# A change to a kernel

A Trainium2 kernel in Tile. Each change is traced through the code before it is run; then its result is given, and at the end why.

## The inputs

From the reference program:

~~~python
D_MODEL = 1024
BATCH = 1
SEQ = 256
DEPTH = 2
CHUNK = 64
LEFT_CHUNKS = 8
BAND_CHUNKS = LEFT_CHUNKS + 1
BAND = BAND_CHUNKS * CHUNK
HEAD_DIM = 64
MIX_WIDTH = D_MODEL
RWKV_WIDTH = MIX_WIDTH // 2
ATT_WIDTH = MIX_WIDTH - RWKV_WIDTH
RWKV_HEADS = RWKV_WIDTH // HEAD_DIM
ATT_HEADS = ATT_WIDTH // HEAD_DIM
DECAY_LORA = 64
AAA_LORA = 64
GATE_LORA = 128
RWKV_COLS = 3 * RWKV_WIDTH + DECAY_LORA + AAA_LORA + GATE_LORA
IN_COLS = RWKV_COLS + 3 * ATT_WIDTH
MAX_REL = 2 * CHUNK
CONV_WIDTH = 31
D_FF = 4 * D_MODEL
NORM_EPS = 1e-6
LN_EPS = 1e-5
GN_EPS = 64e-5
N_MIXERS = 2
A_HEADS = 8
A_DK = 128
A_DV = 128
A_CONV = 5
A_W = A_HEADS * A_DK
A_VW = A_HEADS * A_DV
A_CONV_CH = 2 * A_W + A_VW
A_IN = 2 * A_W + 2 * A_VW + 4 * A_HEADS
B_HEADS = 4
B_DK = 128
B_DV = 256
B_RANK = 16
B_TAU = 16.0
B_KW = B_HEADS * B_DK
B_VW = B_HEADS * B_DV
B_IN = 2 * B_KW + 2 * B_VW + 2 * B_RANK
D_FF_2 = 4 * D_MODEL
DEEPNORM_ALPHA = (2 * DEPTH) ** 0.25
RMS_EPS = 1e-6
F32 = jnp.float32
def setup_inputs(seed=0):
    out = dict(first_inputs(seed))
    for name, value in second_inputs(seed + 1).items():
        if name != "x":
            out[name + "_2"] = value
    return out
def setup_inputs(seed=0):
    import zlib
    import numpy as np
    out = dict(_drawn_inputs(seed))
    spreads = {}
    factors = {'l0_a0': 2.901,
     'l0_k_k': 3.347,
     'l0_lnx_b': 5.583,
     'l1_pw1_b': 5.181,
     'l1_dw_b': 3.132,
     'l1_ln_b': 6.219,
     'l1_pw2_b': 4.07,
     'a_norm_g_2': 8.0,
     'b_gate_b_2': 5.339,
     'b_norm_g_2': 8.0}
    for name, (base, spread) in spreads.items():
        noise = np.random.default_rng([zlib.crc32(name.encode()), seed]).standard_normal(out[name].shape)
        drawn = base * np.exp(spread * noise) if base else spread * noise
        out[name] = __import__('jax').numpy.asarray(drawn.astype(out[name].dtype))
    for name, factor in factors.items():
        out[name] = (out[name] * factor).astype(out[name].dtype)
    return out
~~~

## The kernel

This version passes the check below. Parts that the changes do not touch are left out, as marked.

~~~python
import math
from contextlib import ExitStack
from itertools import chain, islice
import numpy as np
import concourse.bass as bass
import concourse.tile as tile
from concourse import mybir
from concourse._compat import with_exitstack
F32 = mybir.dt.float32
F32R = mybir.dt.float32r
BF16 = mybir.dt.bfloat16
U8 = mybir.dt.uint8
# ... lines 13 to 15 left out
AX = mybir.AxisListType
P = 128
D = 1024
S = 256
KB = D // P
# ... lines 21 to 76 left out
class Kern:
    BUFS = {"s8": 10, "s4": 9, "s2": 7, "h2": 5, "s1": 5, "sm": 10, "raw": 5, "wh": 4, "wl": 4, "ps": 4, "acc": 4}
    def __init__(self, ctx, tc, T):
        self.ctx, self.tc, self.T = ctx, tc, T
# ... lines 81 to 87 left out
        self.side = iter(())
        self.first = self.next_first = self.scaled = self.next_g = None
        self.held = ExitStack()
        self.todo = []
# ... lines 92 to 99 left out
        nc, T = self.nc, self.T
# ... lines 101 to 112 left out
        nc, T = self.nc, self.T
# ... lines 114 to 120 left out
    def t(self, shape, tag, dt=F32):
        self.uid += 1
        p = self.rp if tag in ("raw", "wh", "wl") else self.pp if tag in ("ps", "acc") else self.sp
        return p.tile(list(shape), dt, tag=tag, name=f"{tag}_{self.uid}", bufs=self.BUFS[tag])
    def ps(self, shape=(P, 2, S), tag="ps"):
        return self.t(shape, tag)
# ... lines 127 to 131 left out
    def weave(*gens):
        gens = list(gens)
        while gens:
            for g in list(gens):
                if next(g, 0) == 0:
                    gens.remove(g)
                yield
    @staticmethod
    def stagger(*gens):
        gens, on = list(gens), []
        while gens or on:
            on += gens[:1]
            del gens[:1]
            for g in list(on):
                if next(g, 0) == 0:
                    on.remove(g)
                yield
# ... lines 149 to 152 left out
        for _ in self.side:
            pass
    def mm(self, *a, **k):
        self.nc.tensor.matmul(*a, skip_group_check=True, **k)
# ... lines 157 to 166 left out
        (V or nc.vector).tensor_tensor(lo, raw, hi.bitcast(F32), op=ALU.subtract)
# ... lines 168 to 176 left out
    def wcols(self, w, *c0, **k):
        n = 256 // len(c0)
        return [self.wload(*(w[h * 512:(h + 1) * 512, c:c + n].rearrange("(kb p) f -> p kb f", p=P) for c in c0),
                           **k) for h in range(2)]
# ... lines 181 to 184 left out
    def colpiece_steps(self, ps, cur, xs, tok=False):
# ... lines 186 to 198 left out
        for _ in self.colpiece_steps(*a, **k):
            pass
    def gemm_steps(self, w, starts, xs, evac, tok=(), nxt=None, pre=None):
# ... lines 202 to 222 left out
        for _ in self.gemm_steps(*a, **k):
            pass
    def row_group(self, acc, wd, a, o, k, start, stop, tok):
        for n, (wi, xi) in enumerate(self.PASSES):
# ... lines 227 to 233 left out
            self.mm(out, l, r, start=start and k == 0 and n == 0 and (tok or o % 2 == 0), stop=stop and k == 1 and n == 2)
    def rowpiece(self, acc, wd, a, first, tok):
        for k in range(2):
            for o in range(4 if tok else 8):
                self.row_group(acc, wd, a, o, k, first, False, tok)
    def rows_end(self, acc, pieces, evac, tok):
        one = lambda i, o: [self.row_group(acc, *pieces[i], o, k, False, i == 1, tok) for k in range(2)]
        if not tok:
            for o in range(8):
                one(0, o)
            for o in range(8):
                one(1, o)
                if o % 2:
                    evac(o // 2, acc[o // 2])
            return
        for o in range(4):
            for i in range(2):
                one(i, o)
            evac(o, self.flat(acc[o]))
    def ahead(self):
        self.first = self.next_first and self.next_first()
    def early_weights(self, w, c0s):
        ts = []
        for c0 in c0s:
            t = self.t([P, KB, S], "s8")
            for h in range(2):
                self.nc.sync.dma_start(t[:, 4 * h:4 * h + 4, :], w[h * 512:(h + 1) * 512, c0:c0 + 256]
# ... lines 261 to 280 stand in the diff
    def pair(self):
        return (self.t([P, KB, S], "s8", F32R), self.t([P, KB, S], "s8", F32R))
    def triple(self):
        return (*self.pair(), self.t([P, KB, S], "s8"))
    def bc(self, a, n=2):
        return a[:, None, :].to_broadcast([P, n, a.shape[-1]])
    def rsqrt(self, v, shape, mul=None, eps=None, out=None, V=None):
        V = V or self.nc.vector
        y, t = self.t(shape, "sm") if out is None else out, self.t(shape, "sm")
        if mul is not None:
            a = self.t(shape, "sm")
# ... lines 292 to 294 left out
        for _ in range(3):
# ... lines 296 to 300 left out
    def rsqrt_cols(self, v, V):
        n = v.shape[1]
        y, t = self.t([P, n], "sm"), self.t([P, n], "sm")
# ... lines 304 to 313 left out
        ps = self.ps([P, S])
        self.mm(ps, self.ones, dg, start=True, stop=True)
# ... lines 316 to 323 left out
    def scale_pair(self, x, g, j):
# ... lines 325 to 332 left out
        for kb in (2 * j, 2 * j + 1):
# ... lines 334 to 338 left out
        def square():
            sq = self.t([P, 2, S], "s2") if j else self.squares
# ... lines 341 to 347 left out
    def rms_prep(self, x, g):
# ... lines 349 to 354 left out
        self.todo = []
        xs, sq = self.scaled, self.squares
# ... lines 357 to 359 left out
        def stats():
            ms = self.ps([P, 2])
            self.feat_sums(ms, sq, 0, True)
# ... lines 363 to 368 left out
    def mlp(self, xs, first, up, down, evac, tok, rstd=None, pre=()):
        nc = self.nc
        acc = [self.ps(tag="acc") for _ in range(4)]
# ... lines 372 to 374 left out
        def act(n, ps):
            r = self.t([P, 2, S], "h2")
# ... lines 377 to 380 left out
            a = [self.t([P, 2, S], "s2", F32R) for _ in range(2)]
            self.split(*a, r)
            return a
        def down_piece():
            n = pend[0][0]
            self.rowpiece(acc, *pend.pop(0)[1], n == 0, tok)
        todo = []
# ... lines 388 to 394 stand in the diff
            ps = self.ps()
            todo.append(ps)
            self.colpiece(ps, wu, xs)
            if i < len(pre):
                pre[i]()
            if i + 1 < NP:
                wu = self.wcols(up, (i + 1) * 256)
# ... lines 402 to 405 left out
            for n, ps in enumerate(todo, i + 1 - len(todo)):
# ... lines 407 to 409 left out
                pend.append([n, (n, a) if n == NP - 3 else rows(n, a)])
            todo = []
        self.ahead()
        self.rows_end(acc, [p[1] for p in pend], evac, tok)
    def ffn_pre(self, x, g, up, down):
        nc = self.nc
        wu = self.wcols(up, 0)
        xs, rstd, _, stats = self.rms_prep(x, g)
        out = self.t([P, KB, S], "s8")
        def evac(j, ps):
# ... lines 420 to 430 left out
    def to_feat(self, x, c, xs, j):
# ... lines 432 to 438 left out
        return lambda V: V.tensor_tensor(l, f, h.bitcast(F32), op=ALU.subtract)
    def norm_tail(self, v, xs, add, stat, norm):
        V = InOrder(self.tc, self.nc.vector)
# ... lines 442 to 448 left out
        def finish(c, j):
            fins[c](halves[j])
            low.append(end(c, j))
        def evac(o, ps):
            c, hf = o // 2, o % 2
            add(V, c, halves[hf], ps)
# ... lines 455 to 460 stand in the diff
            if o == 3:
                for f in low:
                    f and f(V)
                self.hold(V.last)
        return evac
    def ln_tail(self, x, gname, bname, feat=True):
        v = self.t([P, 2, D], "s8")
        g, b = self.row(gname, D, self.RSQRT_SCALE), self.row(bname, D)
        xs = self.triple() if feat else None
# ... lines 470 to 472 left out
        def stat(V, c, hf):
            if hf == 0:
                st[c] = self.t([P, 2, 6], "sm")
            V.bn_stats(st[c][:, hf, :], v[:, c, hf * 512:(hf + 1) * 512])
        def norm(V, c):
            mv = self.t([P, 2], "sm")
# ... lines 479 to 481 left out
            def fin(s):
                V.scalar_tensor_tensor(v[:, c, s], v[:, c, s], mv[:, 0:1], g[:, s], ALU.subtract, ALU.mult)
                return V.scalar_tensor_tensor(v[:, c, s], v[:, c, s], rs, b[:, s], ALU.mult, ALU.add)
# ... lines 485 to 491 stand in the diff
    def ffn_final(self, x, g, up, down, gf, feat=True):
        nc = self.nc
        wu = self.wcols(up, 0)
        xs, rstd, _, stats = self.rms_prep(x, g)
        v = self.t([P, 2, D], "s8")
# ... lines 497 to 507 left out
        def stat(V, c, hf):
            if hf == 0:
                ss[c] = self.t([P, 2], "sm")
            sq = self.t([P, 512], "s2")
            nc.scalar.activation(sq, v[:, c, hf * 512:(hf + 1) * 512], AF.Square, accum_out=ss[c][:, hf:hf + 1])
        def norm(V, c):
            sc = self.t([P, 1], "sm")
# ... lines 515 to 518 left out
        evac = self.norm_tail(v, out, add, stat, norm)
# ... lines 520 to 524 left out
    def invert_diag(self, na, up, res, t2="s2", t1="s1"):
        nc = self.nc
        V, A, G = nc.vector, nc.scalar, nc.gpsimd
# ... lines 528 to 568 left out
    def invert_merge(self, na, up, res, t2="s2", t1="s1"):
        nc = self.nc
        V, A, G = nc.vector, nc.scalar, nc.gpsimd
# ... lines 572 to 576 left out
        v1p = self.ps([P, U, 32], tag="acc")
# ... lines 578 to 583 left out
        dtp = self.ps([P, U, 32], tag="acc")
# ... lines 585 to 605 left out
                vp = self.ps([P, 8, w], tag="acc")
# ... lines 607 to 614 left out
                dt = self.ps([P, 8, w], tag="acc")
# ... lines 616 to 619 left out
                    dn = self.ps([P, 8, w], tag="acc")
# ... lines 621 to 631 left out
    def flat(a):
        return a.rearrange("p a b -> p (a b)")
    def invert(self, na, up):
        res = []
# ... lines 636 to 638 left out
    def layer0_mixer(self, x):
        nc, T = self.nc, self.T
        V, A, G = nc.vector, nc.scalar, nc.gpsimd
        ident = self.ident
        W = T["l0_w_in"]
        order = [12, 4, 6, 14, 16, 18, 20, 22, 24, 0, 2, 8, 10]
        w0 = self.wcols(W, order[0] * P)
        self.late_consts()
        xs, rstd, rcol, stats = self.rms_prep(x, "l0_norm_mix")
# ... lines 648 to 666 left out
        def evac(i, ps):
# ... lines 668 to 690 left out
        def upto(n):
            while done[0] < n:
                next(proj, None)
                yield
        v8 = lambda z: z.rearrange("p h (c t) -> p (h c) t", t=P)
        h2 = lambda hb: slice(2 * hb, 2 * hb + 2)
        half = lambda h: slice(64 * (h % 2), 64 * (h % 2) + 64)
        b8 = lambda z: z[:, :, None].to_broadcast([P, 8, 64])
        heads3 = lambda z: z.rearrange("p (h d) -> p h d", d=64)
        mats, E, cols = {}, {}, {}
        def chain1():
# ... lines 702 to 707 left out
                    ps = self.ps(tag="acc")
# ... lines 709 to 723 left out
            ss = self.ps([P, 2, 8], tag="acc")
            for hb in range(4):
                sq = self.t([P, S], "s1")
# ... lines 727 to 745 left out
            cs = self.t([P, 4], "sm")
# ... lines 747 to 751 left out
            ar = self.t([P, 2, 8, P], "s8")
# ... lines 753 to 757 left out
            for hb in range(4):
# ... lines 759 to 763 left out
                for i in range(2):
                    hp, h = half(i), 2 * hb + i
                    ps = self.ps([P, 2, P], tag="acc")
                    for ch in range(2):
                        self.mm(ps[:, ch, :], be[hp, 2 * hb + ch, :], ar[hp, 0, 2 * hb + ch, :], start=True, stop=True)
# ... lines 769 to 775 left out
            ka = self.t([P, 8, P], "s4")
            mats.update(ka=ka)
            V.tensor_tensor(ka, k8, e2, op=ALU.mult)
            yield 2
        def scores0():
            K0 = self.t([P, 2, 8, P], "s8")
            mats["K0"] = K0
            ka, ar = mats["ka"], mats["ar"]
            for ch in range(2):
                for hb in range(4):
                    for i in range(2):
                        h = 2 * hb + i
                        ps = self.ps([P, P])
                        self.mm(ps, ka[half(h), 2 * hb + ch, :], ar[half(h), 0, 2 * hb + ch, :], start=True, stop=True)
                        V.tensor_tensor(K0[:, ch, h, :], ps, self.su, op=ALU.mult)
                    yield
        def token_v():
            v = rkv[2]
            vt = self.t([P, 2, 512], "s4")
            mats["vt"] = vt
            for ch in range(2):
                ps = self.ps([P, 512])
                for hb in range(4):
                    nc.tensor.transpose(ps[:, hb * P:(hb + 1) * P], v[:, hb, ch * P:(ch + 1) * P], ident)
                A.activation(vt[:, ch, :], ps, AF.Copy)
                yield
            for n in ("be", "ka"):
                ps = self.ps([P, 512])
                for hb in range(4):
                    nc.tensor.transpose(ps[:, hb * P:(hb + 1) * P], mats[n][:, 2 * hb, :], ident)
                t = self.t([P, 8, 64], "s2")
                if n == "be":
                    V.scalar_tensor_tensor(t, heads3(ps), -1.0, b8(cols["nn"][:, 0, :]), ALU.mult, ALU.mult)
                else:
                    A.activation(t, heads3(ps), AF.Copy)
                mats[n + "t"] = t
                yield
        def scores1():
            r = rkv[0]
            ar, be, ka = mats["ar"], mats["be"], mats["ka"]
            V.tensor_tensor(ar[:, 1], v8(r), E["e13"][:, :, 1:P + 1], op=ALU.mult)
            K1, B1 = (self.t([P, 2, 8, P], "s8") for _ in range(2))
            mats.update(K1=K1, B1=B1)
            yield
            for ch in range(2):
                for h in range(8):
                    hp, c8 = half(h), 2 * (h // 2) + ch
                    ps = self.ps([P, 2, P])
                    self.mm(ps[:, 0, :], ka[hp, c8, :], ar[hp, 1, c8, :], start=True, stop=True)
                    self.mm(ps[:, 1, :], be[hp, c8, :], ar[hp, 1, c8, :], start=True, stop=True)
                    V.tensor_tensor(K1[:, ch, h, :], ps[:, 0, :], self.triu, op=ALU.mult)
                    V.scalar_tensor_tensor(B1[:, ch, h, :], ps[:, 1, :], cols["nn"][:, ch, h:h + 1], self.ntriu,
                                           ALU.mult, ALU.mult)
                    yield
            mats["scores"] = True
        def gate():
            vt, r = mats["vt"], rkv[0]
            for hb in range(4):
                V.scalar_tensor_tensor(r[:, hb, :], r[:, hb, :], self.col("l0_r_k", hb), k[:, hb, :],
                                       ALU.mult, ALU.mult)
            gt, bv = (self.t([P, 2, 512], "s4") for _ in range(2))
            wr, br = self.row("l0_lnx_w", 512), self.row("l0_lnx_b", 512)
            bs = self.ps([P, 2, 8])
            for hb in range(4):
                for ch in range(2):
                    self.mm(bs[:, ch, 2 * hb:2 * hb + 2], r[:, hb, ch * P:(ch + 1) * P], self.head2,
                            start=True, stop=True)
            yield
            bcol = self.t([P, 2, 8], "sm")
            A.activation(bcol, bs, AF.Copy)
            for ch in range(2):
                ps = self.ps([P, 512])
                self.mm(ps, lo2[:, 1, ch * P:(ch + 1) * P], lora[:, 1, :], start=True, stop=True)
                V.tensor_tensor(heads3(bv[:, ch, :]), heads3(vt[:, ch, :]), b8(bcol[:, ch, :]), op=ALU.mult)
                V.tensor_tensor(bv[:, ch, :], bv[:, ch, :], br, op=ALU.add)
                V.scalar_tensor_tensor(bv[:, ch, :], ps, 0.5, bv[:, ch, :], ALU.mult, ALU.mult)
                V.scalar_tensor_tensor(gt[:, ch, :], ps, 0.5, wr, ALU.mult, ALU.mult)
                yield
            mats["gate"] = gt, bv
        ya = []
        def heads():
            yah = self.t([P, 2, 4, S], "s8", F32R)
            ya.extend(yah[:, i] for i in range(2))
            q_, k_, va = att
            parts = (slice(0, 1), slice(1, 3))
            for hb in range(4):
                hh = [half(i) for i in range(2)]
                sc, sp_, mx, sm, tp = ([None, None] for _ in range(5))
                for i, hp in enumerate(hh):
                    sc[i] = self.t([P, 3, P], "s2")
                    h = 2 * hb + i
                    nc.scalar.dma_start(sc[i], T["bias"][:, h * 3 * P:(h + 1) * 3 * P]
# ... lines 868 to 873 left out
                for i in range(2):
                    V.scalar_tensor_tensor(sc[i], sp_[i], 0.125, sc[i], ALU.mult, ALU.add)
                    mx[i], sm[i] = self.t([P, 2], "sm"), self.t([P, 2], "sm")
                    for n, sl in enumerate(parts):
                        V.tensor_reduce(mx[i][:, n:n + 1], sc[i][:, sl, :], AX.XY, ALU.max)
                    V.tensor_scalar(mx[i], mx[i], -1.0, None, ALU.mult)
                    for n, sl in enumerate(parts):
                        A.activation(sc[i][:, sl, :], sc[i][:, sl, :], AF.Exp, bias=mx[i][:, n:n + 1],
                                     accum_out=sm[i][:, n:n + 1])
                yield
                for i in range(2):
                    V.reciprocal(sm[i], sm[i])
                    V.tensor_scalar(sc[i][:, 0, :], sc[i][:, 0, :], sm[i][:, 0:1], None, ALU.mult)
                    A.activation(sc[i][:, 1:3, :], sc[i][:, 1:3, :], AF.Copy, scale=sm[i][:, 1:2])
# ... lines 888 to 895 left out
                for i, hp in enumerate(hh):
# ... lines 897 to 900 left out
                    self.mm(op[hp, 0, P:S], va[:, 1, hs], sc[i][:, 2, :], start=False, stop=True)
                A.activation(ya[0][:, hb, :], op[:, 0, :], AF.Copy)
                V.tensor_tensor(ya[1][:, hb, :], op[:, 0, :], ya[0][:, hb, :].bitcast(F32), op=ALU.subtract)
                yield
        out = []
        def w_out(hf, ys):
# ... lines 907 to 910 left out
            for j in range(4):
# ... lines 912 to 915 left out
                for f in range(2):
                    for n, (wi, xi) in enumerate(self.PASSES):
                        for kb in range(4):
                            self.mm(ps[:, f, :], cur[wi][:, kb, f * P:(f + 1) * P], ys[xi][:, kb, :],
# ... lines 920 to 924 left out
                    self.scale_pair(out[0], self.next_g, j)
        def attend():
            out.append(self.t([P, KB, S], "s8"))
            nc.scalar.dma_start(out[0], T["xT"].rearrange("(kb p) t -> p kb t", p=P))
            yield from w_out(1, ya)
        def recur():
            vt, ar, XT = mats["vt"], mats["ar"], res[0]
            N0 = self.t([P, 4, 64], "s1")
            U = []
            for ch in range(2):
                R = self.t([P, 8, 64], "h2")
                R4 = R.rearrange("p (h i) d -> p i h d", i=2)
                rps = [self.ps([P, 4, 64], tag="acc") for _ in range(2)]
                for i in range(2):
                    for hb in range(4):
                        h = 2 * hb + i
                        self.mm(rps[i][:, hb, :], mats["K0"][:, ch, h, :], vt[:, ch, h * 64:(h + 1) * 64],
                                start=True, stop=ch == 0)
                        if ch:
                            self.mm(rps[i][:, hb, :], ar[half(i), 0, 2 * hb + ch, :], N0[half(i), hb, :],
# ... lines 945 to 947 left out
                up = self.ps([P, 8, 64], tag="acc")
                for h in range(8):
                    self.mm(up[:, h, :], XT[:, 8 * ch + h, :], R[:, h, :], start=True, stop=True)
                U.append(self.t([P, 8, 64], "h2"))
                A.activation(U[ch], up, AF.Copy)
                yield
                if ch == 0:
                    np_ = self.ps([P, 4, 64], tag="acc")
                    for h in range(8):
                        o = np_[half(h), h // 2, :]
                        self.mm(o, mats["kat"][:, h, :], vt[:, ch, h * 64:(h + 1) * 64], start=True, stop=False)
                        self.mm(o, mats["bet"][:, h, :], U[0][:, h, :], start=False, stop=True)
                    V.tensor_tensor(N0, np_, cols["cs"][:, :, None].to_broadcast([P, 4, 64]), op=ALU.mult)
                    yield
            while "gate" not in mats:
                yield
            gt, bv = mats["gate"]
            ys = []
            for ch in range(2):
                y = self.t([P, 8, 64], "h2")
                ys.append(y)
                y4 = y.rearrange("p (h i) d -> p i h d", i=2)
                yps = [self.ps([P, 4, 64], tag="acc") for _ in range(2)]
                for i in range(2):
                    for hb in range(4):
                        h = 2 * hb + i
                        o = yps[i][:, hb, :]
                        self.mm(o, mats["K1"][:, ch, h, :], vt[:, ch, h * 64:(h + 1) * 64], start=True, stop=False)
                        if ch:
                            self.mm(o, ar[half(i), 1, 2 * hb + ch, :], N0[half(i), hb, :], start=False, stop=False)
                        self.mm(o, mats["B1"][:, ch, h, :], U[ch][:, h, :], start=False, stop=True)
                    A.activation(y4[:, i], yps[i], AF.Copy)
                yield
            for ch, y in enumerate(ys):
                mu = self.t([P, 8], "sm")
                V.tensor_reduce(mu, y, AX.X, ALU.add)
                V.tensor_scalar(mu, mu, 1.0 / 64, None, ALU.mult)
                V.tensor_tensor(y, y, b8(mu), op=ALU.subtract)
                yield
                sq = self.t([P, 8, 64], "h2")
                A.activation(sq, y, AF.Square)
                s2 = self.t([P, 8], "sm")
                V.tensor_reduce(s2, sq, AX.X, ALU.add)
                yield
                rs, _ = self.rsqrt(s2, [P, 8], 1.0 / 64, 64e-5)
                yield
                V.tensor_tensor(y, y, b8(rs), op=ALU.mult)
                yf = y.rearrange("p h d -> p (h d)")
                V.tensor_tensor(yf, yf, gt[:, ch, :], op=ALU.mult)
                V.tensor_tensor(yf, yf, bv[:, ch, :], op=ALU.add)
                yield 2
                tp = self.ps([P, 4, P], tag="acc")
                for hb in range(4):
                    nc.tensor.transpose(tp[:, hb, :], yf[:, hb * P:(hb + 1) * P], ident)
                cs_ = slice(ch * P, (ch + 1) * P)
                A.activation(yr[0][:, :, cs_], tp, AF.Copy)
                V.tensor_tensor(yr[1][:, :, cs_], tp, yr[0][:, :, cs_].bitcast(F32), op=ALU.subtract)
        res = []
        for _ in upto(3):
            pass
        self.side = upto(9)
        self.main(chain1())
        na = [mats["NA"][:, ch] for ch in range(2)]
        self.side = chain(self.side, scores0(), self.weave(upto(13), heads()), token_v(), scores1(), gate(), attend())
        self.main(self.invert_diag(na, (True, True), res, "h2"))
        self.main(self.invert_merge(na, (True, True), res, "h2", "h2"))
        while "bet" not in mats or "kat" not in mats:
            self.tick()
        yr = [self.t([P, 4, S], "s4", F32R) for _ in range(2)]
        self.main(recur())
        self.drain()
        for _ in w_out(0, yr):
# ... lines 1020 to 1024 left out
    def layer1_mixer(self, x):
        nc, T = self.nc, self.T
        V, A, G = nc.vector, nc.scalar, nc.gpsimd
        NPE, LAG = self.NPE, self.LAG
        hb_ = self.t([P, 8], "sm")
        V.tensor_scalar(hb_, self.col("l1_pw1_b", 8, 8), 0.5, None, ALU.mult)
        wh_, bh_ = self.t([P, 8], "sm"), self.t([P, 8], "sm")
        V.tensor_scalar(wh_, self.col("l1_ln_w", 0, 8), 0.5, None, ALU.mult)
        V.tensor_scalar(bh_, self.col("l1_ln_b", 0, 8), 0.5, None, ALU.mult)
        dwh = self.t([P, 248], "s4")
        V.tensor_scalar(dwh, self.col("l1_dw", 0, 248), 0.5, None, ALU.mult)
        c = self.t([P, KB, S], "s8")
        W = T["l1_pw1"]
        load = lambda j: [self.wraw(*(W[h * 512:(h + 1) * 512, c0:c0 + P].rearrange("(kb p) f -> p kb f", p=P)
                                      for c0 in (j * P, D + j * P)), tag=("wh", "wl")[h]) for h in range(2)]
        ahead = [load(j) for j in range(3)]
        xs, rstd, _, stats = self.rms_prep(x, "l1_norm_mix")
        shift = self.t([P, S], "s4")
        sums = self.ps([P, 2, 2], "acc")
# ... lines 1044 to 1052 left out
            cp = cps[j] = self.ps([P, S], tag="acc")
# ... lines 1054 to 1073 left out
        def moments(j):
# ... lines 1075 to 1081 left out
            sq = self.t([P, S], "s1")
# ... lines 1083 to 1108 left out
        V = InOrder(self.tc, V)
        W = T["l1_pw2"]
# ... lines 1111 to 1119 left out
        V.tensor_tensor(m, m, y, op=ALU.mult)
        nm = self.spread(m, -self.RSQRT_SCALE, V)
        yt = self.t([P, KB, S], "s8")
        acc = [self.ps(tag="acc") for _ in range(4)]
        for kb in range(KB):
            self.mm(acc[kb // 2][:, kb % 2, :], self.ident, x[:, kb, :], start=kb % 2 == 0, stop=False)
        out = self.t([P, KB, S], "s8")
        def normal(kb, n):
            s = slice(kb, kb + n)
            cs = c[:, s, :]
# ... lines 1130 to 1141 left out
        def evac(i, ps):
# ... lines 1143 to 1160 left out
        for kb in (4, 6):
            order += [normal(kb, 2)] + [parts(kb)] * (kb >= NF)
        for _ in self.stagger(*order):
            pass
        self.hold(V.last)
        def products(kb, o):
# ... lines 1167 to 1171 left out
            for n, (a, b) in enumerate(ops):
                self.mm(acc[o // 2][:, o % 2, :], a, b, start=False, stop=kb == KB - 1 and n + 1 == len(ops))
        for kb in range(KB - 2):
            for o in range(KB):
                products(kb, o)
        for o in range(KB):
            for kb in (KB - 2, KB - 1):
                products(kb, o)
            if o % 2:
                evac(o // 2, acc[o // 2])
        return out
    def small_x(self, wsrc, n):
        nc = self.nc
        raw = self.t([P, KB, n], "s1")
        nc.scalar.dma_start(raw, wsrc.rearrange("(kb p) f -> p kb f", p=P))
        hi, lo = self.t([P, KB, n], "s1", F32R), self.t([P, KB, n], "s1", F32R)
        self.split(hi, lo, raw)
        return hi, lo
    def mixer_out(self, x, w, ys, g, b):
        v, xs, evac = self.ln_tail(x, g, b)
        acc = [self.ps(tag="acc") for _ in range(4)]
        pieces = []
        for i in range(4):
            pieces.append((self.wrows(w, i), [y[:, 2 * i:2 * i + 2, :] for y in ys]))
            if 0 < i < 3:
                self.rowpiece(acc, *pieces[i - 1], i == 1, True)
        self.ahead()
        self.rows_end(acc, pieces[2:], evac, True)
# ... lines 1200 to 1213 stand in the diff
        na_, hg_ = gd[:, 11, 0, :], gd[:, 11, 1, 0:1]
        ba = self.ps([P, 2, 32], "acc")
        for c in range(2):
            n = 0
            for wi, xi in self.PASSES:
                for kb in range(KB):
                    self.mm(ba[:, c, :], xs[xi][:, kb, c * P:(c + 1) * P], wb[wi][:, kb, :], start=n == 0, stop=n == 23)
# ... lines 1221 to 1233 left out
        def gate_sums():
            cps = self.ps([P, 2, 2, 16], "acc")
            for i, (f, b) in enumerate(((self.triu, self.tril), (self.sl, self.su))):
# ... lines 1237 to 1242 left out
        KQ, VT, Z = {}, {}, {}
        sk = {}
        done = [0]
        def silu(z, ps):
# ... lines 1247 to 1254 stand in the diff
            part, hg, j = plan[i]
            done[0] = i
            hs = slice(4 * hg, 4 * hg + 4)
            if part == 3:
                if j == 0:
                    Z[hg] = self.t([P, 2, 512], "s4")
                silu(Z[hg][:, :, 256 * j:256 * (j + 1)], ps)
                return None
            if part == 1 and j == 0:
                KQ[hg] = self.t([P, 4, 2, 2, P], "s8")
            if part < 2 and j == 0:
                sk[hg, part] = self.t([P, 2, 4], "sm")
            if part == 2 and j == 0:
                VT[hg] = self.t([P, 2, 4, P], "s4")
# ... lines 1269 to 1316 left out
        def upto(n):
            while done[0] < n:
                if next(proj, self) is self:
                    return
                yield
        go = lambda n: [None for _ in islice(proj, n)]
        cols = lambda hg, d, u: slice(d * 8 + 4 * hg + u, d * 8 + 4 * hg + u + 1)
        NA, DM, QD, KD, INV = {}, {}, {}, {}, ([], [])
# ... lines 1325 to 1364 left out
        def recur(hg):
            kq, vt, qd, kd = KQ[hg], VT[hg], QD[hg], KD[hg]
            XT = INV[hg].pop()
# ... lines 1368 to 1370 left out
            def scaled_u(d, c, rhs):
                up = self.ps([P, 4, P], tag="acc")
# ... lines 1373 to 1380 left out
                gp = self.ps([P, 4, P], "acc")
# ... lines 1382 to 1388 left out
                sp_ = self.ps([P, 4, P], tag="acc")
# ... lines 1390 to 1395 left out
                rp = self.ps([P, 4, P], tag="acc")
# ... lines 1397 to 1406 left out
                op = self.ps([P, 4, P], tag="acc")
# ... lines 1408 to 1414 left out
            f = self.t([P, 2, 4], "sm")
            for c in range(2):
                sq = self.t([P, 4, P], "h2")
                A.activation(sq, o[:, c], AF.Square)
                V.tensor_reduce(f[:, c, :], sq, AX.X, ALU.add)
# ... lines 1420 to 1422 left out
            rs, _ = self.rsqrt(f, [P, 2, 4], 1.0 / P, 1e-6)
            V.tensor_tensor(f, rs, n, op=ALU.mult)
            O.append((o, f))
            yield
        def diag1():
            yield from self.invert_diag(units(1), UP, INV[1])
        go(4)
        gate_chain()
        go(5)
        gate_sums()
# ... lines 1433 to 1438 stand in the diff
        self.main(self.invert_diag(units(0), UP, INV[0], "h2"))
        self.main(self.invert_merge(units(0), UP, INV[0], "h2", "h2"))
        for _ in upto(max(after(0, 0), after(2, 0))):
            pass
        self.side = chain(upto(after(1, 1)), decays(1, "ps"), grams(1, "ps"), diag1(), upto(14))
# ... lines 1444 to 1446 left out
        self.main(self.invert_merge(units(1), UP, INV[1], "h2", "h2"))
        for _ in upto(max(after(0, 1), after(2, 1))):
# ... lines 1449 to 1452 left out
        for hg in range(2):
            o, f = O[hg]
            z = Z[hg]
            for c in range(2):
# ... lines 1457 to 1462 left out
                bs, cs = slice(4 * hg, 4 * hg + 4), slice(c * P, (c + 1) * P)
                A.activation(yh[:, bs, cs], tp, AF.Copy, scale=hg_)
                V.scalar_tensor_tensor(yl[:, bs, cs], tp, hg_, yh[:, bs, cs].bitcast(F32), ALU.mult, ALU.subtract)
# ... lines 1466 to 1479 stand in the diff
        n = 0
        for wi, xi in self.PASSES:
            for kb in range(KB):
                self.mm(gp, wl[wi][:, kb, :], xs[xi][:, kb, :], start=n == 0, stop=n == 23)
# ... lines 1484 to 1487 left out
        for d in range(2):
            gate = self.t([P, 4, S], "s4")
            tmp = self.t([P, 4, S], "s4")
            for j in range(2):
# ... lines 1492 to 1495 left out
                for f in range(2):
# ... lines 1497 to 1499 left out
                    A.activation(gate[:, h, :], lp[:, f, :], AF.Identity, bias=bc)
            A.activation(tmp, tmp, AF.Exp, scale=-1.0)
            A.activation(tmp, tmp, AF.Ln, bias=self.one)
            V.scalar_tensor_tensor(gate, gate, 0.0, tmp, ALU.min, ALU.subtract)
            b = tmp
            bf, gf = b.rearrange("p h t -> p (h t)"), gate.rearrange("p h t -> p (h t)")
# ... lines 1506 to 1509 left out
            bs.append(b)
        def evac_qk(i, ps):
            if i < 2:
                A.activation(q[:, 2 * i:2 * i + 2, :], ps, AF.Copy, scale=P ** -0.5)
            else:
                A.activation(k[:, 2 * i - 4:2 * i - 2, :], ps, AF.Copy)
# ... lines 1516 to 1523 stand in the diff
            if i < 4:
                A.activation(va[:, :, s], ps, AF.Copy)
            else:
# ... lines 1527 to 1531 left out
                ps = self.ps([P, 4, P], tag="acc")
# ... lines 1533 to 1537 left out
        def level(l):
# ... lines 1539 to 1542 left out
            ek, eq = self.t([P, 4, S], "s4"), self.t([P, 4, S], "s4")
            if l < 8:
                h = 1 << (l - 1)
                blk = lambda z: z.rearrange("p h (n t) -> p (h n) t", t=2 * h)
                for d in range(2):
                    src, dst = blk(bs[d]), self.t([P, 4, S], "s4")
# ... lines 1549 to 1551 left out
                    first, second = slice(0, h), slice(h, 2 * h)
# ... lines 1553 to 1571 left out
        self.side = self.gemm_steps(W, starts, xs, lambda i, ps: evac_v(i + 2, ps), tok=range(6))
# ... lines 1573 to 1579 left out
        for hp in range(2):
            o = self.t([P, 2, 2, 256], "s4")
            for hh in range(2):
                h = 2 * hp + hh
                op = self.ps(tag="acc")
# ... lines 1585 to 1589 left out
                sq = self.t([P, 2, S], "s2")
                A.activation(sq, op, AF.Square)
                V.tensor_reduce(f[:, :, h], sq, AX.X, ALU.add)
            rs, _ = self.rsqrt(f[:, :, 2 * hp:2 * hp + 2], [P, 2, 2], 1.0 / 256, 1e-6)
# ... lines 1594 to 1597 left out
            for dv in range(2):
# ... lines 1599 to 1605 left out
                V.scalar_tensor_tensor(yl[:, bl, :], tp, hgc[:, dv:dv + 1], yh[:, bl, :].bitcast(F32),
                                       ALU.mult, ALU.subtract)
        return self.mixer_out(x, T["b_w_out_2"], (yh, yl), "ln1_g1", "ln1_b1")
    def run(self):
        nc, T = self.nc, self.T
        self.consts()
        x = self.t([P, KB, S], "s8")
# ... lines 1613 to 1619 left out
        self.next_g = "l1_norm_ffn"
        x = self.layer1_mixer(x)
        self.next_g = None
        self.next_first = self.first2
# ... lines 1624 to 1630 stand in the diff
        self.held.close()
@with_exitstack
def kernel_body(ctx: ExitStack, tc: tile.TileContext, T):
    Kern(ctx, tc, T).run()
_ROWS = ("l0_lnx_w", "l0_lnx_b", "final_norm")
def _layout(inputs):
# ... lines 1637 to 1639 left out
    for name, w in _COLS:
# ... lines 1641 to 1649 left out
        cols.append(v.reshape(P, w))
# ... lines 1651 to 1673 left out
def kernel(**inputs):
# ... lines 1675 to 1677 left out
    arrays, T = {}, {}
    for name, arr in _layout(inputs).items():
        arrays[name] = arr
        T[name] = nc.dram_tensor(name, arr.shape, mybir.dt.from_np(arr.dtype), kind="ExternalInput").ap()
    T["out"] = nc.dram_tensor("out", (S, D), F32, kind="ExternalOutput").ap()
# ... lines 1683 to 1686 left out
~~~

## The check

Each version is built for the chip and then run in the instruction-level simulator with its race detector on. The run must end, and the outputs must be finite and agree with the reference within bounds. A version can fail by a data race, a semaphore race, a deadlock, NaN or inf, wrong values, a read of memory that it has not written, or a refusal by the build. The simulator fills memory that was never written with NaN and refuses most reads of bytes that still belong to an earlier tile. Tile gives a tile its slot at its first write; tiles of one tag take their slots in the order in which the code first writes them, while other ready work may be reordered; a deadlock over slots is found when the kernel is built.

## Change 1, to the kernel above

~~~diff
--- before.py
+++ after.py
@@ -261,20 +261,32 @@
                                        .rearrange("(kb p) f -> p kb f", p=P))
             ts.append(t)
         return ts
-    def early_pieces(self, ws, x, tok):
-        ps = [self.ps() for _ in range(2)]
-        for c in range(2):
+    def early_pieces(self, ws, tok, x, evac=None):
+        ps = None if tok else [self.ps() for _ in range(2)]
+        def block(c):
             cs = slice(c * P, (c + 1) * P)
+            out = self.ps() if tok else None
             for h in range(2):
                 for i, w in enumerate(ws):
                     for kb in range(4 * h, 4 * h + 4):
                         if tok:
-                            self.mm(ps[c][:, i, :], x[:, kb, cs], w[:, kb, :], start=kb == 0 and i == 0, stop=kb == KB - 1)
+                            self.mm(out[:, i, :], x[:, kb, cs], w[:, kb, :], start=kb == 0 and i == 0, stop=kb == KB - 1)
                             continue
                         for f in range(2):
                             self.mm(ps[i][:, f, cs], w[:, kb, f * P:(f + 1) * P], x[:, kb, cs],
-                                    start=c == 0 and kb == 0 and f == 0, stop=kb == KB - 1)
-        return ps
+                                    start=c == 0 and kb == 0 and f == 0, stop=c == 1 and kb == KB - 1)
+            return out
+        return block, ps
+    def begin(self, x):
+        ws, tok, rest = self.first
+        block, ps = self.early_pieces(ws, tok, x)
+        self.first = block, block(0) if tok else ps, rest
+    def begun(self, first, x):
+        if not self.first:
+            self.first = first()
+            self.begin(x)
+        first, self.first = self.first, None
+        return first
     def split(self, hi, lo, src):
         self.nc.scalar.activation(hi, src, AF.Copy)
         self.nc.vector.tensor_tensor(lo, src, hi.bitcast(F32), op=ALU.subtract)
@@ -388,7 +400,8 @@
         n0 = 0
         wu = first
         if len(xs) > 2:
-            todo = self.early_pieces(first, xs[2], False)
+            block, todo, _ = first
+            block(1)
             n0 = 2
             wu = self.wcols(up, 2 * 256)
         for i in range(n0, NP):
@@ -455,6 +468,8 @@
             stat(V, c, hf)
             if o % 2:
                 fins.append(norm(V, c))
+                if o == 3 and self.first:
+                    self.begin(xs[2])
                 finish(c, 0)
             if o >= 2:
                 finish(o - 2, 1)
@@ -485,7 +500,7 @@
             return fin
         return v, xs, self.norm_tail(v, xs, add, stat, norm)
     def ffn_post(self, x, xs, up, down, g, b, feat=True):
-        wu = self.first or self.early_weights(up, (0, 256))
+        wu = self.begun(lambda: (self.early_weights(up, (0, 256)), False, None), xs[2])
         v, xs_, evac = self.ln_tail(x, g, b, feat)
         self.mlp(xs, wu, up, down, evac, True)
         return v, xs_
@@ -1200,14 +1215,14 @@
         return v, xs
     def first2(self):
         W = self.T["a_w_in_2"]
-        return self.small_x(self.T["wba"], 32), self.early_weights(W, (3072, 3328)), self.wcols(W, 1024, tags=("s4", "s4"))
+        small = self.small_x(self.T["wba"], 32)
+        return self.early_weights(W, (3072, 3328)), True, (small, self.wcols(W, 1024, tags=("s4", "s4")))
     def layer2_mixer(self, x, xs):
         nc, T = self.nc, self.T
         V, A, G = nc.vector, nc.scalar, nc.gpsimd
         W = T["a_w_in_2"]
         ident = self.ident
-        wb, we, w0 = self.first or self.first2()
-        early = self.early_pieces(we, xs[2], True)
+        block, early, (wb, w0) = self.begun(self.first2, xs[2])
         gd = self.t([P, 12, 2, 16], "s2")
         bet, gg, ab, gc, net, ek, nb2, bnk, bnp = (gd[:, i] for i in range(9))
         nk, ivk, nq = (gd[:, 9 + i // 2, :, 8 * (i % 2):8 * (i % 2) + 8] for i in range(3))
@@ -1247,8 +1262,7 @@
             A.activation(z, ps, AF.Tanh, scale=0.5)
             V.scalar_tensor_tensor(z, z, 1.0, ps, ALU.add, ALU.mult)
         Z[0] = self.t([P, 2, 512], "s4")
-        for c in range(2):
-            silu(Z[0][:, c, :], self.flat(early[c]))
+        silu(Z[0][:, 0, :], self.flat(early))
         plan = [(part, hg, j) for part, hg in ((1, 0), (0, 0), (2, 0), (1, 1), (0, 1), (2, 1), (3, 1)) for j in range(2)]
         after = lambda part, hg: min(plan.index((part, hg, 1)) + 1, len(plan))
         def evac(i, ps):
@@ -1433,6 +1447,7 @@
         for _ in decays(0, "acc"):
             pass
         go(6)
+        silu(Z[0][:, 1, :], self.flat(block(1)))
         for _ in grams(0, "acc"):
             pass
         self.side = upto(after(1, 1))
@@ -1466,14 +1481,14 @@
         return self.mixer_out(x, T["a_w_out_2"], (yh, yl), "ln1_g0", "ln1_b0")
     def first3(self):
         W = self.T["b_w_in_2"]
-        return self.small_x(self.T["wgl"], 32), self.early_weights(W, (1024, 1280)), self.wcols(W, 0, tags=("s4", "s4"))
+        small = self.small_x(self.T["wgl"], 32)
+        return self.early_weights(W, (1024, 1280)), True, (small, self.wcols(W, 0, tags=("s4", "s4")))
     def layer3_mixer(self, x, xs):
         nc, T = self.nc, self.T
         V, A, G = nc.vector, nc.scalar, nc.gpsimd
         W = T["b_w_in_2"]
         q, k = (self.t([P, 4, S], "s4") for _ in range(2))
-        wl, we, w0 = self.first or self.first3()
-        early = self.early_pieces(we, xs[2], True)
+        block, early, (wl, w0) = self.begun(self.first3, xs[2])
         gw = self.t([32, 1024], "s4")
         nc.scalar.dma_start(gw, T["gw"])
         gp = self.ps([32, S])
@@ -1516,8 +1531,8 @@
         self.gemm(W, [256 * i for i in range(4)], xs, evac_qk, nxt=w0)
         st = self.t([P, 4, 2, S], "s8")
         va = self.t([P, 2, 1024], "s8")
-        for c in range(2):
-            A.activation(va[:, c, 0:512], self.flat(early[c]), AF.Copy)
+        A.activation(va[:, 0, 0:512], self.flat(early), AF.Copy)
+        A.activation(va[:, 1, 0:512], self.flat(block(1)), AF.Copy)
         zr = self.t([P, 2, 1024], "s8")
         def evac_v(i, ps):
             s = slice(256 * (i % 4), 256 * (i % 4) + 256)
@@ -1624,7 +1639,7 @@
         x, xs = self.ffn_final(x, "l1_norm_ffn", T["l1_ffn_up"], T["l1_ffn_down"], "final_norm")
         for i, mixer, then in ((0, self.layer2_mixer, self.first3), (1, self.layer3_mixer, None)):
             up, down = T["mlp_w1_2"][i], T["mlp_w2_2"][i]
-            self.next_first = lambda: self.early_weights(up, (0, 256))
+            self.next_first = lambda: (self.early_weights(up, (0, 256)), False, None)
             x, xs = mixer(x, xs)
             self.next_first = then
             x, xs = self.ffn_post(x, xs, up, down, f"ln2_g{i}", f"ln2_b{i}", i == 0)
~~~

### Trace

1. The hunks, in the diff's order.
- H1: `early_pieces` returns a closure `block(c)` and `ps`. The tok path allocates one "ps" tile per call. The non-tok `stop` gains `c == 1`. New are `begin` and `begun`, which rewrite `self.first`. Touches tag "ps" (bufs 4; `[P,2,256]` fp32 is 2 KiB, one bank).
- H2: `mlp` unpacks `first`, takes `todo` from it and calls `block(1)`.
- H3: the `evac` of `norm_tail` calls `self.begin(xs[2])` at `o == 3`, between `norm(V, c)` and `finish(c, 0)`. Reads `xs[2]` (tag "s8") and the early weights.
- H4: `ffn_post` takes `wu` from `begun`.
- H5: `first2` returns `(weights, True, rest)`; `layer2_mixer` uses `begun`.
- H6: only `Z[0][:, 0, :]` gets its `silu` early.
- H7: `block(1)` and `silu(Z[0][:, 1, :])` move behind `go(6)`.
- H8: as H5, for `first3` and `layer3_mixer`.
- H9: `va[:, 0, 0:512]` from `early`, `va[:, 1, 0:512]` from `block(1)`.
- H10: `next_first` returns a 3-tuple.

2. H3 with H1: is `xs[2][:, kb, 0:128]` written before the new reader? `rows_end` with tok calls `evac(o, ...)` for o = 0..3, with `c, hf = o // 2, o % 2`.
- o=0: `add`, `stat` only.
- o=1: `norm(V, 0)`, `finish(0, 0)`.
- o=2: `finish(0, 1)`.
- o=3: `norm(V, 1)`, `begin`, `finish(1, 0)`, `finish(1, 1)`, then the `low` closures.
On the tok path `block(0)` reads `x[:, kb, 0:128]` for kb 0..7, token block 0. Both halves of c=0 have passed `finish` by o=2. `finish` calls `end(c, j)`; the lines that write `xs[2]` (432 to 438, 442 to 448) are left out. The printed deferred closure is `V.tensor_tensor(l, f, h.bitcast(F32), op=ALU.subtract)`: it reads `f` and `h` and writes only the low part `l`, so `f` is written when `end` runs, before o=3. The printed order puts the writers of block 0 ahead of this read.

3. H1, `begin`: which blocks are issued? The line is `self.first = block, block(0) if tok else ps, rest`. The commas make three elements, and the middle one is `block(0) if tok else ps`. With tok True, `block(0)` runs and its tile is stored. With tok False, the conditional yields `ps` and `block(0)` is never evaluated. No other line calls `block(0)`: `begun` only calls `begin`, and `mlp` calls `block(1)` alone.

4. Which callers have tok False? H10 sets `next_first` to `(self.early_weights(up, (0, 256)), False, None)`. `mixer_out` calls `self.ahead()` before `rows_end`, so `self.first` holds that tuple at o=3, and `ln_tail` has `feat=True`, so `xs` is a triple. `begin` allocates `ps[0]`, `ps[1]` and issues no matmul. `ffn_post` gets `(block, ps, None)` from `begun`, and `len(xs) > 2` holds. The fallback lambda in H4 is also tok False. Both `ffn_post` calls (i = 0, 1) take this path.

5. H2, `block(1)` run by hand: `cs = 128:256`.
- First: h=0, i=0, kb=0, f=0 writes `ps[0][:, 0, 128:256]`, bytes 512..1023 of the bank; `start = c == 0 and ...` is False.
- Next: f=1 writes `ps[0][:, 1, 128:256]`, bytes 1536..2047; start False.
- Middle: h=1, i=0, kb=4, the same two regions, start False, stop False.
- Last: h=1, i=1, kb=7, f=1 into `ps[1][:, 1, 128:256]`, stop True.
All 32 matmuls lack `start`, since c is 1 throughout. Bytes 0..511 and 1024..1535 of both tiles, the columns of tokens 0..127, get no writer. Before the change the loop `for c in range(2)` wrote them, and its first matmul per tile carried `start`.

6. What does the first matmul do without `start`? The Trainium skill, PSUM — Partial Sum Buffer, states that a matmul without the first flag adds where the written-bit is set and overwrites where it is clear, and that the bits belong to the physical bank. The "ps" slots were used before, for example by full-width `colpiece` tiles. So the kb=0 matmul into `ps[0]` meets bits left by an earlier tile and, where they are set, accumulates onto that tile's bytes. Which earlier tile held the slot cannot be formed from the printed lines.

7. Who reads the unwritten columns? `todo` holds both tiles; after `colpiece` for i=2 the loop `for n, ps in enumerate(todo, i + 1 - len(todo))` runs n = 0, 1, 2. Its body (407 to 409) and that of `act(n, ps)` (377 to 380) are left out. `act` allocates `r = self.t([P, 2, S], "h2")` and splits all of it into `[P, 2, S]` tiles, so all 256 token columns of `ps` are consumed. Columns 0..127 of `ps[0]` were never written under that tile's name and sit in a reused slot: they still belong to an earlier tile, and the simulator refuses such a read. Those columns lack a writer on every schedule.

8. Tok path PSUM flags (H1, H5, H8). `out[:, 0, :]` starts at kb=0, i=0 and clears the bank's bits; `out[:, 1, :]` at kb=0 finds them clear and overwrites, on disjoint columns, with matmuls in program order on TensorE. Each tile is fully written, 2×256 columns. Operands are SBUF in, PSUM out.

9. Slot question for "ps" (4 slots). In layer 2, `early` is first written at o=3 of `ffn_final` and held until `silu(Z[0][:, 0, :])`; `to_feat` transposes for c=1 have three other slots if they use "ps". In layer 3, `early` is held through `gp` and the qk `gemm`: one held slot, where two were held before. In `mlp`, the two tiles get slots only at their first write in `block(1)`. No cycle shows on "ps".

10. H7 lengthens the life of the two early weight tiles ("s8", bufs 10) and `xs[2]` up to `go(6)`. Live by then: two weights, the `xs` triple, `v`, `KQ[0]`, about seven, plus tiles in left-out lines. A build-time slot deadlock is possible but the total cannot be formed. H9 similarly holds two weights while `st` and `va` arrive: two weights, three `xs`, `v`, `va` make seven, under 10.

11. `Z[0][:, 1, :]` is written after `go(6)`; its reader `z = Z[hg]` stands after both recurrences, so the writer comes first. `self.first` is reset to None in `begun`, and `ahead` sets None when `then` is None, so the last `ffn_post` with `feat` False never evaluates `xs[2]` on None.

12. Weighing. The certain fault is step 3: `block(0)` is skipped for tok False, so the first `ffn_post`, after `layer2_mixer`, accumulates without `start` into reused banks and then reads columns 0..127 of `ps[0]` and `ps[1]` that no instruction wrote for those tiles. A slot deadlock on "s8" (step 10) would come earlier, at build, but is only possible. Wrong values would follow only if the stale read were let through. The forecast is a refused read of PSUM bytes that still hold another tile's data.

Verdict before the run: it reads memory that it has not written, or goes out of bounds (chance of passing: 2 in 100).

### Result

The version read memory that it had not written, or went out of bounds.

~~~text
RuntimeError: Attempt to read data for psum tensor ps_1441_10086 (id: 303) accessed memory that's potentially conflicting with
  - ps_1435_10029 (line 124, id: 301)
~~~

## Trying a fix

Steps 3 and 5 found this fault. The tile being read, `ps_1441_10086` (id 303), is likely one of `begin`'s two non-tok tiles; `ps_1435_10029` (id 301), allocated at line 124, still owns the bytes that the skipped `block(0)` should have claimed.

~~~diff
--- before.py
+++ after.py
@@ -281,5 +281,6 @@
         ws, tok, rest = self.first
         block, ps = self.early_pieces(ws, tok, x)
-        self.first = block, block(0) if tok else ps, rest
+        out = block(0)
+        self.first = block, out if tok else ps, rest
     def begun(self, first, x):
         if not self.first:
~~~

Both kinds now issue token block 0 in `begin`. For non-tok, its `start` clears each bank's bits, and `block(1)` fills the other columns, so both tiles are fully written. The new risk is that two of four "ps" slots are held while `finish(1, 0)` and `finish(1, 1)` run, leaving two, likely enough for `to_feat`. The failing version already got past the build, so the "s8" worry of step 10 weighs little. Chance of passing: 88 in 100.

The patched version passed the check.

The pass confirms that `block(0)` on both paths gives both tiles their missing writers and their `start` matmuls; the patched version was not run on a chip. The patch cures the fault: block 0 of the MLP's first pieces is now issued in `begin`, ahead of `block(1)`, and nothing of the change is given up. That the refused tile was one of `begin`'s two stays likely.

## Why change 1 failed

A conditional expression evaluates only the branch it takes, so a call inside it that also does work is skipped on the other branch. Before the change, `for c in range(2)` in `early_pieces` ran both blocks whatever `tok` was, and with `tok` False only its c = 0 pass carried `start`.

A chip would be harmed (not run): the Trainium skill, PSUM — Partial Sum Buffer, states that PSUM data persists and that a matmul without the first flag adds where the written-bit is set. Tokens 0..127 would take stale values, and tokens 128..255 could add onto stale sums, with no error.

The trace in hindsight. Steps 3 and 5 decided it and hold. Step 2 rested on left-out lines for the writer of `xs[2]`; the patched version reads block 0 at `o == 3` on both paths and passes, which bears out that order. Step 7 inferred the full-width read from the shape of `r`, the body of `act` being left out. Step 10's "s8" counts were partial, and its count for H9 leaves out `st`, an "s8" tile that the same sentence names as arriving; the failing version got past the build, and the patched version passed, which rules out the slot deadlock left open there and bears out step 9. The result does not say which instruction read.

To carry over. When a loop over blocks becomes a closure called from separate places, list for each value of a flag such as `tok` which calls are really evaluated, above all a call inside a conditional expression. Then check that every column of the PSUM tile that is read has a writer and that the `start` matmul is still issued ahead of the matmuls that rely on it.
